# A change to a kernel

A Trainium2 kernel in raw Bass. Each change is traced through the code before it is run; then its result is given, and at the end why.

## The inputs

From the reference program:

~~~python
D_MODEL = 1024
BATCH = 1
SEQ = 512
DEPTH = 2
N_MIXERS = 2
N_SUBLAYERS = 3
ATTN_HEADS = 8
ATTN_HEAD_DIM = D_MODEL // (2 * ATTN_HEADS)
ATTN_V_DIM = 2 * ATTN_HEAD_DIM
Q_BLOCK = 128
NUM_BUCKETS = 32
MAX_DISTANCE = 128
HGRN_EXPAND = 128
HGRN_HEADS = D_MODEL // HGRN_EXPAND
HGRN_FORGET_DIM = HGRN_HEADS * HGRN_EXPAND
HGRN_HEAD_V = D_MODEL // HGRN_HEADS
HGRN_CHUNK = 64
D_FF = 2816
N_ATTN_LAYERS = (DEPTH + 1) // 2
N_HGRN_LAYERS = DEPTH // 2
EPS = 1e-6
DEPTH_2 = 1
GLA_HEADS = 4
GLA_DK = 48
GLA_DV = 96
GLA_GATE_RANK = 16
GLA_GATE_NORM = 16.0
GLA_CHUNK = 64
DSA_HEADS = 6
DSA_DH = 64
IDX_HEADS = 4
IDX_DIM = 32
TOPK_MAX = 256
QUERY_BLOCK = 128
POOL_GROUPS = 4
POOL_GC = 64
POOL_WINDOWS = (2, 4, 8, 16)
REL_BUCKETS = 32
REL_MAX_DIST = 128
GLA_W = GLA_HEADS * GLA_DV
DSA_W = DSA_HEADS * DSA_DH
POOL_W = POOL_GROUPS * POOL_GC
D_MIX = GLA_W + DSA_W + POOL_W
IN_COLS = sum(IN_SIZES)
_drawn_inputs = setup_inputs
def setup_inputs(seed=0):
    out = dict(first_inputs(seed))
    for name, value in second_inputs(seed + 1).items():
        if name != "x":
            out[name + "_2"] = value
    return out
def setup_inputs(seed=0):
    import zlib
    import numpy as np
    out = dict(_drawn_inputs(seed))
    spreads = {}
    factors = {'norm_g': 4.046,
     'attn_q_gain': 8.0,
     'attn_k_gain': 8.0,
     'attn_subln_gain': 8.0,
     'hgrn_out_gain': 25.08,
     'gla_gate_b_2': 18.137,
     'gla_norm_g_2': 22.685,
     'rel_bias_2': 64.0,
     'pool_scale_2': 18.654,
     'norm_g_2': 3.616,
     'gla_gate_w2_2': 3.954}
    for name, (base, spread) in spreads.items():
        noise = np.random.default_rng([zlib.crc32(name.encode()), seed]).standard_normal(out[name].shape)
        drawn = base * np.exp(spread * noise) if base else spread * noise
        out[name] = jnp.asarray(drawn.astype(out[name].dtype))
    for name, factor in factors.items():
        out[name] = (out[name] * factor).astype(out[name].dtype)
    return out
~~~

## The kernel

This version passes the check below. Parts that the changes do not touch are left out, as marked.

~~~python
from contextlib import ExitStack
import concourse.bass as bass
from concourse import mybir
P = 128
T = 512
D = 1024
KD = D // P
TT = T // P
FF = 2816
KF = FF // P
KH = KF // 2
SLOT = KH * P
EPS = 1e-6
HEADS = 8
HD = 64
LEVELS = 7
GH, GK, GV = 4, 48, 96
DH = 6
IH = 4
TOPK = 128
LAMBDA_INIT = 0.2
NEG = -1.0e30
LOW = -3.0e38
ALU = mybir.AluOpType
ACT = mybir.ActivationFunctionType
F32 = mybir.dt.float32
F32R = mybir.dt.float32r
AX_X = mybir.AxisListType.X
SIZES = (("gq", 192), ("gk", 192), ("gv", 384), ("gz", 16), ("ggate", 384), ("dq", 384), ("dk", 384),
# ... lines 30 to 51 left out
SECOND = second_blocks()
NATURAL = ("gv", "dv")
UP, DOWN = 2 * KF, 2 * KD
FIRST = {}
# ... lines 56 to 60 left out
BLOCKS = _at
def tiles_of(n):
    for f in ("F0", "F1", "F2", "F3"):
        if FIRST[f] + UP <= n < FIRST[f] + UP + DOWN:
            return KH
    return 9 if n >= FIRST["OUT"] else KD
class Line:
    def __init__(self, eng, own):
        self.eng, self.own, self.count, self.last, self.i, self.per = eng, own, {}, None, None, {}
    def __call__(self, ins, sem=None):
        sem = sem or self.own
        ins.then_inc(sem, 1)
        self.count[sem.name] = self.count.get(sem.name, 0) + 1
        self.last = sem
        return ins
    def value(self, sem):
        n = self.count.get(sem.name, 0)
        per = self.per.get(sem.name, 0)
        return self.i * per + n if self.i is not None and per else n
    def settle(self):
        if self.last is not None:
            self.eng.wait_ge(self.last, self.value(self.last))
# ... lines 83 to 96 left out
def program(nc, x, c, ada_w, ada_b, norm_g, ffn_w_in, ffn_w_down, attn_w_qkv, attn_w_o, attn_q_gain,
# ... lines 98 to 101 left out
    with ctx:
        def sb(name, shape, dt=F32, where=ctx):
            return where.enter_context(nc.sbuf_tensor(name, shape, dt))
        def sem(name):
            return ctx.enter_context(nc.semaphore(name))
# ... lines 107 to 112 left out
        ada = sb("ada", [P, 4, D])
        ada_sum = sb("ada_sum", [P, D])
        ident = sb("ident", [P, P])
        ones = sb("ones", [P, P])
# ... lines 117 to 120 left out
        cact = sb("cact", [P, KD])
# ... lines 122 to 124 left out
        sumsq = sb("sumsq", [P, T])
# ... lines 126 to 128 left out
        tmp = sb("tmp", [P, 4, T])
# ... lines 130 to 161 left out
        masks = sb("masks", [P, 8, P], F32, ph)
        hE, hqE, hkE, hP = (ada[:, i, :].rearrange("p (a n) -> p a n", n=T) for i in range(4))
        heG, hqG = tmp[:, 2, :], tmp[:, 3, :]
        hkd = sb("hkd", [P, T], F32, ph)
        hkn = sb("hkn", [P, T], F32, ph)
        hst = (rows[:, 0, :], rows[:, 1, :], hkn[:, 3 * P:4 * P])
        ho = ada_sum[:, 0:T]
        zero = ada_sum[:, T:2 * T]
        reset = ada_sum[:, 0:T]
        ph.close()
        ph = ExitStack()
# ... lines 173 to 181 left out
        s2 = sb("s2", [P, 3, 1, T], F32, ph)
        spare = ada[:, :, :].rearrange("p a (b n) -> p (a b) n", n=T)
        work, at2 = spare[:, 0:6, :], spare[:, 6:8, :]
        o2 = ada_sum[:, :].rearrange("p (a n) -> p a n", n=T)
        gE = s2[:, :, 0, :]
        poolw = sb("poolw", [P, 2, P], F32, ph)
# ... lines 188 to 194 left out
        B = [ctx.enter_context(nc.psum_tensor(f"bank{i}", [P, T], F32)) for i in range(8)]
        bias_dram = nc.dram_tensor("bias_scratch", (2, 8, P, 640), F32)
# ... lines 197 to 201 left out
        used = sem("used")
        ada_used = sem("ada_used")
        ada_done = sem("ada_done")
        setup = sem("setup")
        setup2 = sem("setup2")
# ... lines 207 to 212 left out
        sum_ready = sem("sum_ready")
        rms_ps = sem("rms_ps")
        rstd_ready = sem("rstd_ready")
        t_ready = sem("t_ready")
        hhi_ready = sem("hhi_ready")
# ... lines 218 to 295 left out
        def norm_col(i, j):
            return cols[:, 0, 8 * i + j:8 * i + j + 1]
        C_C, C_HG, C_LB, C_SUB, C_PS, C_QG, C_KG, C_GB, C_GN, C_AB = 64, 72, 80, 88, 89, 91, 92, 93, 95, 96
        L_EPS, L_ONE, L_NLAM, L_ZERO = 0, 1, 2, 3
# ... lines 300 to 313 left out
        def plus(i, per, base):
            return base if i is None else i * per + base
        HORDER = [("q", j) for j in range(8)] + [("v", j) for j in range(8)] + \
                 [("g", j) for j in range(8)] + [("f", j) for j in range(8)]
        HCOL = {"q": 0, "f": 1, "v": 2, "g": 3}
        FFN = (("F0", 0, 0, 3, 6), ("F1", 0, 1, 9, 9), ("F2", 1, 0, 0, 0), ("F3", 1, 1, 0, 0))
        def landings(n):
            total = 0
            for m in range(n % 4, n + 1, 4):
                if m >= FIRST["OUT"]:
                    total += 2
                elif m >= FIRST["P2"]:
                    total += len(SECOND[m - FIRST["P2"]][2])
                else:
                    total += 1
            return 16 * total
        def tmp_out(t):
            return tmp[:, 2 * (t % 2):2 * (t % 2) + 2, :]
        def load_ada(pool, q, kk, l, col, i=None):
            if q or kk >= 4:
                pool.wait_ge(ada_used, plus(i, 8, 8 * q + kk - 3))
            pool.dma_start(ada[:, kk % 4, :], ada_v[l, kk, :, col])\
                .then_inc((ada_landed if q < 3 else ada_landed_sw)[kk % 4], 16)
        def ada_loads(pool, q0, parts):
            with pool.Fori(0, parts) as i:
                for kk in range(8):
                    load_ada(pool, q0, kk, q0 // 9, bass.ds(plus(i, D, (q0 % 9) * D), D), i)
        def hgrn_pool(pool, line):
            g = nc.gpsimd
# ... lines 343 to 366 left out
        def level_at(n):
            return n // LEVELS * (LEVELS + 1) + n % LEVELS + 1
        def pv_h(h):
            return HEADS * TT + h
        def bias_tiles(act, dst, m, heads):
            src = bass.AP(tensor=bias_dram, offset=m * 8 * P * 640 + P - 1, ap=[[639, P], [P * 640, heads], [1, T]])
            act.dma_start(dst, src).then_inc(toep_in, 16)
        def split_hi(act, line, n, i=None):
            if n >= BLOCKS:
                return
            k = tiles_of(n)
            base = landings(n)
            act.wait_ge(landed[n % 4], plus(i, 16, base))
            if n >= 2:
                act.wait_ge(used, plus(i, 4, n - 1))
            if k == 9:
                line(nc.scalar.activation(w_hi[0:GV, n % 2, 0:GH * P], raw[0:GV, n % 4, 0:GH * P], ACT.Copy))
                line(nc.scalar.activation(w_hi[:, n % 2, GH * P:9 * P], raw[:, n % 4, GH * P:9 * P], ACT.Copy), hi_ready)
            else:
                line(nc.scalar.activation(w_hi[:, n % 2, 0:k * P], raw[:, n % 4, 0:k * P], ACT.Copy), hi_ready)
        def split_lo(dve, line, n, i=None):
            if n >= BLOCKS:
                return
            k = tiles_of(n)
            dve.wait_ge(hi_ready, plus(i, 4, n + 1))
            if k == 9:
                line(nc.vector.tensor_tensor(w_lo[0:GV, n % 2, 0:GH * P], raw[0:GV, n % 4, 0:GH * P],
                                             w_hi[0:GV, n % 2, 0:GH * P].bitcast(F32), ALU.subtract))
                line(nc.vector.tensor_tensor(w_lo[:, n % 2, GH * P:9 * P], raw[:, n % 4, GH * P:9 * P],
                                             w_hi[:, n % 2, GH * P:9 * P].bitcast(F32), ALU.subtract), lo_ready)
            else:
                line(nc.vector.tensor_tensor(w_lo[:, n % 2, 0:k * P], raw[:, n % 4, 0:k * P],
                                             w_hi[:, n % 2, 0:k * P].bitcast(F32), ALU.subtract), lo_ready)
        def residual_dve(dve, line, n, j, i=None):
            jj = plus(i, 2, j)
            dve.wait_ge(used, plus(i, 4, n + 1))
            bank = B[j % 2]
            xj = xT[:, bass.ds(jj, 1), :].rearrange("p a n -> p (a n)") if i is not None else xT[:, j, :]
            gc = gate_col[:, bass.ds(jj, 1)] if i is not None else gate_col[:, j:j + 1]
            line(nc.vector.scalar_tensor_tensor(out=xj, in0=bank[:, :], scalar=gc, in1=xj,
                                                op0=ALU.mult, op1=ALU.add), x_ready)
            dve.wait_ge(sq_ready, line.value(x_ready))
            line(nc.vector.tensor_tensor(sumsq[:, :], sumsq[:, :], sq[:, :], ALU.add), sum_ready)
        def residual_act(act, line, count, j, i=None):
            jj = plus(i, 2, j)
            act.wait_ge(x_ready, plus(i, 2, count))
            xj = xT[:, bass.ds(jj, 1), :].rearrange("p a n -> p (a n)") if i is not None else xT[:, j, :]
            line(nc.scalar.activation(sq[:, :], xj, ACT.Square), sq_ready)
        def product(pe, n, out_ap, xs, i=None, waits=None, rows_of=None):
# ... lines 416 to 428 left out
        H_TILES = [(h_hi[:, k, :], h_lo[:, k, :]) for k in range(KD)]
# ... lines 430 to 455 left out
        def norm_pe(pe, m):
            pe.wait_ge(sum_ready, KD * (m + 1))
            nc.tensor.matmul(B[5][:, :], ones[:, :], sumsq[:, :], start=True, stop=True).then_inc(rms_ps, 1)
        def norm_act(act, line, m, after):
            nc.scalar.preload_act_table_set("natural_log_exp_and_others")
            act.wait_ge(rms_ps, m + 1)
            line(nc.scalar.activation(lnt[:, :], B[5][:, :], ACT.Ln, bias=eps_c, scale=1.0 / D))
            line.settle()
            line(nc.scalar.activation(rstd[:, :], lnt[:, :], ACT.Exp, scale=-0.5), rstd_ready)
            if after:
                nc.scalar.preload_act_table(after)
            if m == 7:
                return
            for j in range(KD):
                act.wait_ge(t_ready, KD * m + j + 1)
                shift = mod[:, 24 * m + j:24 * m + j + 1] if m < 6 else small[:, 7:8]
                line(nc.scalar.activation(h_hi[:, j, :], tmp[:, j % 4, :], ACT.Identity, bias=shift), hhi_ready)
        def norm_dve(dve, line, m):
            if m < 6:
                line(nc.vector.tensor_scalar(scale_col[:, :], mod[:, 24 * m + 8:24 * m + 16], 1.0, None, ALU.add))
                line(nc.vector.tensor_scalar(gate_col[:, :], mod[:, 24 * m + 16:24 * m + 24],
                                             1.0 if m % 3 == 1 else 0.5, None, ALU.mult))
                line.settle()
                line(nc.vector.tensor_tensor(scale_col[:, :], scale_col[:, :], cols[:, 0, 8 * m:8 * m + 8], ALU.mult))
            else:
                line(nc.vector.tensor_copy(scale_col[:, :], cols[:, 0, 8 * m:8 * m + 8]))
                line(nc.vector.memset(gate_col[:, :], 1.0))
            dve.wait_ge(rstd_ready, m + 1)
            line(nc.vector.memset(sumsq[:, :], 0.0))
            line.settle()
            if m == 7:
                return
            def lower(j):
                dve.wait_ge(hhi_ready, KD * m + j + 1)
                shift = mod[:, 24 * m + j:24 * m + j + 1] if m < 6 else small[:, 7:8]
                line(nc.vector.scalar_tensor_tensor(out=h_lo[:, j, :], in0=tmp[:, j % 4, :], scalar=shift,
                                                    in1=h_hi[:, j, :].bitcast(F32), op0=ALU.add,
                                                    op1=ALU.subtract), h_ready)
            for j in range(KD):
                if j >= 4:
                    dve.wait_ge(h_ready, KD * m + j - 3)
                line(nc.vector.scalar_tensor_tensor(out=tmp[:, j % 4, :], in0=xT[:, j, :],
                                                    scalar=scale_col[:, j:j + 1], in1=rstd[:, :],
                                                    op0=ALU.mult, op1=ALU.mult), t_ready)
                if j:
                    lower(j - 1)
            lower(KD - 1)
        NORM_OF = {"F0": 0, "QKV": 1, "F1": 2, "F2": 3, "HIN": 4, "F3": 5, "P2": 6}
        RES_OF = {"F0": 1, "WO": 2, "F1": 3, "F2": 4, "HO": 5, "F3": 6, "OUT": 7}
        def ffn_pe(pe, name, fidx, q0, parts):
            n0 = FIRST[name]
            hb = KD * NORM_OF[name]
            def up(n, i, m, with_ada):
                for s in range(2):
                    pe.wait_ge(g_ready, plus(i, 2, 1 + KF * fidx + 2 * m + s))
                    for b in range(2):
                        product(pe, n + 2 * s + b, B[2 * s + b][:, :], H_TILES, i,
                                (h_ready, hb + 1) if s == b == 0 else None)
                if with_ada:
                    ada_pe(pe, q0 + m, i)
            if parts:
                with pe.Fori(0, parts) as i:
                    up(n0, i, 0, True)
            with pe.Fori(0, KF // 2 - parts) as i:
                up(n0 + 4 * parts, i, parts, False)
            pe.wait_ge(g_ready, 2 + KF * (fidx + 1))
            xb = KD * RES_OF[name]
            with pe.Fori(0, KD // 2) as i:
                for s in range(2):
                    pe.wait_ge(x_ready, plus(i, 2, xb + s - 1))
                    bank = B[s][:, :]
                    for b in range(2):
                        n = n0 + UP + 2 * s + b
                        pe.wait_ge(lo_ready, plus(i, 4, n + 1))
                        for k in range(KH):
                            f = b * KH + k
                            wh, wl = w_hi[:, n % 2, k * P:(k + 1) * P], w_lo[:, n % 2, k * P:(k + 1) * P]
                            nc.tensor.matmul(bank, wh, g_hi[:, f, :], start=(f == 0), stop=False)
                            nc.tensor.matmul(bank, wh, g_lo[:, f, :], start=False, stop=False)
                            last = nc.tensor.matmul(bank, wl, g_hi[:, f, :], start=False, stop=(f == KF - 1))
                        last.then_inc(used, 1)
        def ada_pe(pe, q, i=None):
            pe.wait_ge(ada_used, plus(i, 8, 8 * q + 8))
            for j in range(KD):
                col = B[4][:, bass.ds(plus(i, 8, 8 * q + j), 1)] if i is not None else B[4][:, 8 * q + j:8 * q + j + 1]
                last = nc.tensor.matmul(col, ada_sum[:, j * P:(j + 1) * P], ones[:, 0:1], start=True, stop=True)
            last.then_inc(ada_done, 1)
        def ada_dve(dve, line, q, kk, i=None):
            if q < 3:
                dve.wait_ge(ada_landed[kk % 4], 16 * (2 * q + kk // 4 + 1))
            else:
                dve.wait_ge(ada_landed_sw[kk % 4], plus(i, 32, 16 * (2 * (q - 3) + kk // 4 + 1)))
            if kk == 0:
                if q or i is not None:
                    dve.wait_ge(ada_done, plus(i, 1, q))
                line(nc.vector.tensor_scalar(ada_sum[:, :], ada[:, 0, :], cact[:, 0:1], None, ALU.mult), ada_used)
            else:
                dve.wait_ge(ada_used, plus(i, 8, 8 * q + kk))
                line(nc.vector.scalar_tensor_tensor(out=ada_sum[:, :], in0=ada[:, kk % 4, :],
                                                    scalar=cact[:, kk:kk + 1], in1=ada_sum[:, :],
                                                    op0=ALU.mult, op1=ALU.add), ada_used)
        def ada_take(dve, line, q0, parts):
            dve.wait_ge(ada_done, q0 + parts)
            a, b = 8 * q0, 8 * (q0 + parts)
            m = min(b, P)
            if a < m:
                line(nc.vector.tensor_tensor(mod[:, a:m], B[4][:, a:m], cols[:, 1, a:m], ALU.add))
            if b > P:
                line(nc.vector.tensor_tensor(mod[:, P:b], B[4][:, P:b], cols[:, 0, C_AB:C_AB + b - P], ALU.add))
            line.settle()
        def ffn_act(act, line, name, fidx, parts):
            n0 = FIRST[name]
            def up(n, i, m):
                for s in range(2):
                    split_hi(act, line, n + 2 * s + 1, i)
                    split_hi(act, line, n + 2 * s + 2, i)
                    f0 = KF * fidx + 2 * m + s
                    act.wait_ge(used, plus(i, 4, n + 2 * s + 2))
                    if f0:
                        act.wait_ge(gt_ready, plus(i, 2, f0))
                    line(nc.scalar.activation(sq[:, :], B[2 * s][:, :], ACT.Silu), silu_ready)
                    act.wait_ge(gt_ready, plus(i, 2, f0 + 1))
                    fi = g_hi[:, bass.ds(plus(i, 2, 2 * m + s), 1), :].rearrange("p a n -> p (a n)")
                    line(nc.scalar.activation(fi, tmp[:, s, :], ACT.Copy), ghi_ready)
            if n0 == 0:
                up(n0, None, 0)
            k = 1 if n0 == 0 else 0
            line.loop(k, KF // 2 - 1, lambda i: up(n0 + 4 * k, i, k), ((hi_ready, 4), (silu_ready, 2), (ghi_ready, 2)))
            up(n0 + 4 * (KF // 2 - 1), None, KF // 2 - 1)
            xb = KD * RES_OF[name]
            def down(n, i, m):
                for s in range(2):
                    split_hi(act, line, n + 2 * s + 1, i)
                    split_hi(act, line, n + 2 * s + 2, i)
                    residual_act(act, line, xb + 2 * m + s + 1, 2 * m + s, i)
            line.loop(0, KD // 2 - 1, lambda i: down(n0 + UP, i, 0), ((hi_ready, 4), (sq_ready, 2)))
            down(n0 + UP + 4 * (KD // 2 - 1), None, KD // 2 - 1)
        def ffn_dve(dve, line, name, fidx, q0, parts):
            n0 = FIRST[name]
            def up(n, i, m, with_ada):
                for s in range(2):
                    split_lo(dve, line, n + 2 * s + 1, i)
                    if with_ada:
                        for kk in ((0, 1, 2), (5, 6, 7))[s]:
                            ada_dve(dve, line, q0 + m, kk, i)
                    split_lo(dve, line, n + 2 * s + 2, i)
                    f0 = KF * fidx + 2 * m + s
                    dve.wait_ge(silu_ready, plus(i, 2, f0 + 1))
                    dve.wait_ge(g_ready, plus(i, 2, f0 + 2))
                    line(nc.vector.tensor_tensor(tmp[:, s, :], sq[:, :], B[2 * s + 1][:, :], ALU.mult), gt_ready)
                    if with_ada:
                        for kk in ((3, 4), ())[s]:
                            ada_dve(dve, line, q0 + m, kk, i)
                    dve.wait_ge(ghi_ready, plus(i, 2, f0 + 1))
                    f = bass.ds(plus(i, 2, 2 * m + s), 1)
                    line(nc.vector.tensor_tensor(g_lo[:, f, :].rearrange("p a n -> p (a n)"), tmp[:, s, :],
                                                 g_hi[:, f, :].rearrange("p a n -> p (a n)").bitcast(F32),
                                                 ALU.subtract), g_ready)
            per = ((lo_ready, 4), (gt_ready, 2), (g_ready, 2))
            line.loop(0, parts, lambda i: up(n0, i, 0, True), per + ((ada_used, 8),))
            line.loop(parts, KF // 2 - 1, lambda i: up(n0 + 4 * parts, i, parts, False), per)
            up(n0 + 4 * (KF // 2 - 1), None, KF // 2 - 1, False)
            if parts:
                ada_take(dve, line, q0, parts)
            def down(n, i, m):
                for s in range(2):
                    split_lo(dve, line, n + 2 * s + 1, i)
                    split_lo(dve, line, n + 2 * s + 2, i)
                    residual_dve(dve, line, n + 2 * s + 1, 2 * m + s, i)
            line.loop(0, KD // 2 - 1, lambda i: down(n0 + UP, i, 0), ((lo_ready, 4), (x_ready, 2), (sum_ready, 2)))
            down(n0 + UP + 4 * (KD // 2 - 1), None, KD // 2 - 1)
        def back_pe(pe, name, ybase, tiles, rows_of=None, pair=None):
            xb = KD * RES_OF[name]
            for j in range(KD):
                if j >= 2:
                    pe.wait_ge(x_ready, xb + j - 1)
                if j == 0:
                    pe.wait_ge(y_ready, ybase)
                xs = [tuple(half[0:(rows_of[k] if rows_of else P)] for half in (pair or y_pair)(k)) for k in range(tiles)]
                product(pe, FIRST[name] + j, B[j % 2][:, :], xs, rows_of=rows_of)
        def back_act(act, line, name):
            for j in range(KD):
                split_hi(act, line, FIRST[name] + j + 1)
                residual_act(act, line, KD * RES_OF[name] + j + 1, j)
        def back_dve(dve, line, name):
            for j in range(KD):
                split_lo(dve, line, FIRST[name] + j + 1)
                residual_dve(dve, line, FIRST[name] + j, j)
        def score_bank(u, comps, cc):
            return B[3 + (cc if comps == 2 else u % 2)]
        def rows_pe(pe, base, heads, comps, q_of, k_of, v_of, o_rows, ready, extra):
            n = heads * TT
            at = at1 if comps == 2 else at2
            def step(u):
                if u < n:
# ... lines 651 to 657 left out
                    for cc in range(comps):
                        last = nc.tensor.matmul(score_bank(u, comps, cc)[:, 0:w], q_of(h, cc)[:, i * P:(i + 1) * P],
                                                k_of(h, cc)[:, 0:w], start=True, stop=True)
                    last.then_inc(S_ps, 1)
                if 2 <= u < n + 2:
# ... lines 663 to 689 left out
        def a_of(comps):
            return s1 if comps == 2 else s2
        def m_col(u, cc):
            return small[:, 24 + 2 * (u % 3) + cc:25 + 2 * (u % 3) + cc]
        def l_col(u, cc):
            return small[:, 32 + 2 * (u % 3) + cc:33 + 2 * (u % 3) + cc]
# ... lines 696 to 741 left out
            def step(u):
                if u < n:
                    maxima(u)
                if 1 <= u < n + 1:
                    weights(u - 1)
                for lag, f in extra:
                    if u >= lag and u - lag < n and (u - lag) % TT == TT - 1:
                        f((u - lag) // TT)
# ... lines 750 to 774 left out
        DRAIN = 10
        def head_out_act(act, line, m, osb, osq, pv):
            act.wait_ge(pv_done, pv)
            if m:
                act.wait_ge(o_ss, m)
                act.wait_ge(y_t, m)
            line(nc.scalar.activation(osb, B[6][:, :], ACT.Copy))
            line(nc.scalar.activation(osq, B[6][:, :], ACT.Square), o_sq)
        def head_rs_act(act, line, m, bank, ors):
            act.wait_ge(o_ss, m + 1)
            if m:
                act.wait_ge(y_t, m)
            line(nc.scalar.activation(ors, bank[:, :], ACT.Ln, bias=eps_c, scale=1.0 / P))
            line.settle()
            line(nc.scalar.activation(ors, ors, ACT.Exp, scale=-0.5), o_rs)
        def head_hi_act(act, line, m, hi, y):
            act.wait_ge(y_t, m + 1)
            line(nc.scalar.activation(hi, y, ACT.Copy), y_hi)
        def head_out_dve(dve, line, m, osb, gain, ors, y, gate=None, y1=None):
            dve.wait_ge(o_rs, m + 1)
            dve.wait_ge(y_ready, m)
            if gate is None:
                line(nc.vector.scalar_tensor_tensor(out=y, in0=osb, scalar=gain, in1=ors,
                                                    op0=ALU.mult, op1=ALU.mult), y_t)
            else:
                line(nc.vector.scalar_tensor_tensor(out=y1, in0=osb, scalar=gain, in1=ors,
                                                    op0=ALU.mult, op1=ALU.mult))
                line.settle()
                line(nc.vector.tensor_tensor(y, y1, gate, ALU.mult), y_t)
        def head_lo_dve(dve, line, m, hi, lo, y):
            dve.wait_ge(y_hi, m + 1)
            line(nc.vector.tensor_tensor(lo, y, hi.bitcast(F32), ALU.subtract), y_ready)
        O2 = 2 * HEADS + GH
        STEP_AT = (0, 1, 3, 4)
        def passes(heads, blocks, steps_at):
            out, u = [], 0
            for g in range(heads + 1):
                for half in range(2 * blocks):
                    b = g * blocks + half // 2 if g < heads else None
                    st = None
                    if g and half in steps_at:
                        st, u = u, u + 1
                    out.append((b, half % 2, st))
            return out
        def attention_pe(pe):
            n0 = FIRST["QKV"]
            def sums(h):
                pe.wait_ge(o_sq, h + 1)
                if h:
                    pe.wait_ge(o_rs, h)
                nc.tensor.matmul(B[7][:, :], ones[:, :], osq1[:, :], start=True, stop=True).then_inc(o_ss, 1)
            def aux(b):
                pe.wait_ge(headsq, b + 1)
                if b:
                    pe.wait_ge(headrs, b)
                if b % 3 < 2:
                    nc.tensor.matmul(B[2][:, :], halves[:, :], sq[:, :], start=True, stop=True).then_inc(headss, 1)
                else:
                    for c_ in range(TT):
                        s = slice(c_ * P, (c_ + 1) * P)
                        last = nc.tensor.transpose(B[2][:, s], avT[:, s], ident[:, :])
                    last.then_inc(headss, 1)
            def ready(pe, h):
                pe.wait_ge(headn, 2 * h + 2)
                pe.wait_ge(headrs, 3 * h + 3)
# ... lines 840 to 842 left out
            for b, half, st in passes(HEADS, 3, STEP_AT):
                if b is not None:
                    if half == 0 and b >= 2:
                        pe.wait_ge(headsq, b - 1)
                    product_part(pe, n0 + b, B[b % 2], half, (h_ready, KD + 1) if b == 0 else None)
                    if half == 0 and b:
                        aux(b - 1)
                if b is None and st == TT * (HEADS - 1):
                    aux(3 * HEADS - 1)
                if st is not None:
                    step(st)
            for u in range(HEADS * TT, HEADS * TT + DRAIN):
# ... lines 855 to 870 left out
            def copy(b):
                h = b // 3
                act.wait_ge(used, n0 + b + 1)
                if b:
                    act.wait_ge(headss, b)
                if h >= 2:
                    act.wait_ge(S_ps, TT * (h - 1))
                if b % 3 < 2:
                    line(nc.scalar.activation((aq, ak)[b % 3][:, h % 2, :], B[b % 2][:, :], ACT.Copy))
                    line(nc.scalar.activation(sq[:, :], B[b % 2][:, :], ACT.Square), headsq)
                else:
                    line(nc.scalar.activation(avT[:, :], B[b % 2][:, :], ACT.Copy), headsq)
# ... lines 883 to 901 left out
            def norm(b):
                if b % 3 == 2:
                    return
                dst = (aq, ak)[b % 3][:, (b // 3) % 2, :]
                gain = qg_c if b % 3 == 0 else cols[:, 0, C_KG:C_KG + 1]
                dve.wait_ge(headrs, b + 1)
                line(nc.vector.scalar_tensor_tensor(out=dst, in0=dst, scalar=gain, in1=rstd[:, :],
                                                    op0=ALU.mult, op1=ALU.mult), headn)
# ... lines 910 to 924 left out
        def value_in(act, line, m, bank):
            if m >= 2:
                act.wait_ge(vt_ps, m - 1)
            line(nc.scalar.activation(tmp[:, m % 2, :], bank[:, :], ACT.Copy), epi_free)
        def value_turn(pe, m, copied):
            pe.wait_ge(epi_free, copied)
            if m >= 2:
                pe.wait_ge(vt_out, m - 1)
            for c_ in range(TT):
                s = slice(c_ * P, (c_ + 1) * P)
                last = nc.tensor.transpose(B[6 + m % 2][:, s], tmp[:, m % 2, s], ident[:, :])
            last.then_inc(vt_ps, 1)
        def value_out(act, line, m, dst):
            act.wait_ge(vt_ps, m + 1)
            line(nc.scalar.activation(dst, B[6 + m % 2][:, :].rearrange("p (t n) -> p t n", n=P), ACT.Copy), vt_out)
        def hin_pe(pe):
            n0 = FIRST["HIN"]
            for b, (kind, j) in enumerate(HORDER):
                if 4 <= b < 28:
                    pe.wait_ge(epi_free, b - 3)
                elif b >= 28:
                    pe.wait_ge(f_arg, b - 27)
                product(pe, n0 + b, B[b % 4][:, :], H_TILES, waits=(h_ready, KD * 4 + 1) if b == 0 else None)
                if b and HORDER[b - 1][0] == "v":
                    value_turn(pe, HORDER[b - 1][1], b)
# ... lines 950 to 1007 left out
        def hgrn_pe(pe):
# ... lines 1009 to 1028 left out
            def output(h, v):
                n = h * nlev + v
                if v == 0:
                    if h:
                        pe.wait_ge(o_sq, HEADS + h)
                    nc.tensor.matmul(B[6][:, :], ones[:, :], zero[:, :], start=True, stop=False, skip_group_check=True)
                pe.wait_ge(lv_P, n + 1)
                for c_ in range(TT):
                    s = slice(c_ * P, (c_ + 1) * P)
                    last = nc.tensor.matmul(B[6][:, s], hv[:, c_, h * P:(h + 1) * P], hP[:, n % 2, s],
                                            start=False, stop=False, skip_group_check=True)
                last.then_inc(lv_O, 1)
            for h in range(HEADS):
# ... lines 1042 to 1070 left out
                if h:
                    pe.wait_ge(o_rs, HEADS + h)
                nc.tensor.matmul(B[7][:, :], ones[:, :], sq[:, :], start=True, stop=True).then_inc(o_ss, 1)
        def hgrn_act(act, line):
            def finish_a(h):
                head_out_act(act, line, HEADS + h, ho[:, :], sq[:, :], pv_h(h) + 1)
                head_rs_act(act, line, HEADS + h, B[7], rstd[:, :])
            def finish_b(h):
                head_hi_act(act, line, HEADS + h, h_hi[:, h, :], tmp[:, 0, :])
# ... lines 1080 to 1111 left out
            def dist(h, v):
                n = h * LEVELS + v
                if n >= 2:
                    dve.wait_ge(lv_k, n - 1)
                    dve.wait_ge(lv_q, n - 1)
                half = 1 << v
                Gv = hG[:, h, :].rearrange("p (b w) -> p b w", w=2 * half)
                ref = Gv[:, :, half - 1:half].broadcast_to((P, T // (2 * half), 2 * half))
                line(nc.vector.tensor_tensor(hE[:, n % 2, :].rearrange("p (b w) -> p b w", w=2 * half), Gv, ref,
                                             ALU.subtract), lv_D)
            def query(h, v):
                n = h * LEVELS + v
                dve.wait_ge(lv_E, n + 1)
                if n >= 2:
                    dve.wait_ge(lv_S, level_at(n - 2))
                line(nc.vector.tensor_tensor(hqE[:, n % 2, :], hq[:, h, :], hE[:, n % 2, :], ALU.mult), lv_q)
            def mask(h, v):
                n = h * nlev + v
                dve.wait_ge(lv_S, n + 1)
                if n >= 2:
                    dve.wait_ge(lv_O, n - 1)
                m = masks[:, v:v + 1, :].broadcast_to((P, TT, P))
                line(nc.vector.tensor_tensor(hP[:, n % 2, :].rearrange("p (c t) -> p c t", t=P),
                                             B[n % 2][:, :].rearrange("p (c t) -> p c t", t=P), m, ALU.mult), lv_P)
            def finish(h):
                head_out_dve(dve, line, HEADS + h, ho[:, :], cols[:, 0, C_HG + h:C_HG + h + 1], rstd[:, :], tmp[:, 0, :],
                             hg[:, h, :], tmp[:, 1, :])
                head_lo_dve(dve, line, HEADS + h, h_hi[:, h, :], h_lo[:, h, :], tmp[:, 0, :])
# ... lines 1140 to 1167 left out
        GATES = ("ggate", "dgate", "pgate")
# ... lines 1169 to 1201 left out
        def y_pair(k):
            return (h_hi[:, k, :], h_lo[:, k, :]) if k < KD else (y8_hi[:, :], y8_lo[:, :])
        def y_act(act, line, m, tile, r=P):
            act.wait_ge(y_t, m + 1)
            line(nc.scalar.activation(y_pair(tile)[0][0:r], tmp[0:r, 0, :], ACT.Copy), y_hi)
        def y_dve(dve, line, m, tile, r=P):
            dve.wait_ge(y_hi, m + 1)
            hi, lo = y_pair(tile)
            line(nc.vector.tensor_tensor(lo[0:r], tmp[0:r, 0, :], hi[0:r].bitcast(F32), ALU.subtract), y_ready)
        def values_before(b):
            return HEADS + sum(kind in NATURAL for kind, _, _ in SECOND[:b])
        def second_pe(pe):
# ... lines 1214 to 1230 left out
            for t in range(2):
# ... lines 1232 to 1257 left out
                for r in range(2):
# ... lines 1259 to 1275 left out
                    if h:
                        pe.wait_ge(o_rs, M2 + h)
                    t_.matmul(B[3][:, :], ones[0:GV, :], sq[0:GV, :], start=True, stop=True).then_inc(o_ss, 1)
            for t in range(2):
                pe.wait_ge(pl_d, t + 1)
                t_.matmul(B[2][:, :] if t else B[5][:, :], poolw[:, t, :], work[:, 4 + t, :],
                          start=True, stop=True).then_inc(pl_y, 1)
            pe.wait_ge(y_ready, M2 + GH + 2)
            for i in range(1, TT):
# ... lines 1285 to 1368 left out
            def out_pair(h):
                if h % 2 == 0:
                    return
                act.wait_ge(pv_done, PV2 + GH + TT * (h + 1))
                act.wait_ge(y_t, M2 + GH + 2 + h // 2)
                line(s_.activation(o2[:, (h // 2) % 2, :], B[6][:, :], ACT.Copy), o_sq)
            def hi_pair(h):
                if h % 2:
                    y_act(act, line, M2 + GH + 2 + h // 2, 4 + h // 2)
# ... lines 1378 to 1380 left out
        def second_dve(dve, line):
            v_ = nc.vector
            n0 = FIRST["P2"]
            for b in range(len(SECOND)):
                split_lo(dve, line, n0 + b + 1)
            dve.wait_ge(gl_z, 1)
            dve.wait_ge(phase_const, 2)
# ... lines 1388 to 1499 left out
            def gate_pair(h):
                if h % 2 == 0:
                    return
                m = M2 + GH + 2 + h // 2
                dve.wait_ge(o_sq, O2 + h // 2 + 1)
                dve.wait_ge(y_ready, m)
                line(v_.tensor_tensor(tmp[:, 0, :], o2[:, (h // 2) % 2, :], z["dgate"][:, h // 2, :], ALU.mult), y_t)
            def lo_pair(h):
                if h % 2:
                    y_dve(dve, line, M2 + GH + 2 + h // 2, 4 + h // 2)
# ... lines 1510 to 1513 left out
        def _(sp):
            sp.dma_start(x_rows[:, :, :], x[0].rearrange("(t p) d -> p t d", p=P)).then_inc(setup2, 16)
            def slot(n, k):
                return raw[:, n % 4, 0:k * P].rearrange("p (k n) -> p k n", n=P)
            def load(n, src, i=None, k=KD):
                if n >= 4 or i is not None:
                    sp.wait_ge(lo_ready, plus(i, 4, n - 3))
                sp.dma_start(slot(n, k), src).then_inc(landed[n % 4], 16)
            for q in range(3):
                for kk in range(8):
                    load_ada(sp, q, kk, 0, slice(q * D, (q + 1) * D))
            def feed_forward(name, l, s, q0, parts):
                n0 = FIRST[name]
                def up(n, i, m, with_ada):
                    for b in range(4):
                        col = bass.ds(plus(i, 2 * P, m * 2 * P + (b // 2) * P + (b % 2) * FF), P)
                        load(n + b, up_v[l, s, :, :, col], i)
                k = 0
                if n0 == 0:
                    up(0, None, 0, True)
                    k = 1
                if parts > k:
                    with sp.Fori(0, parts - k) as i:
                        up(n0 + 4 * k, i, k, True)
                    k = parts
                with sp.Fori(0, KF // 2 - k) as i:
# ... lines 1540 to 1543 left out
            def plain(name, view, count, width=None):
                with sp.Fori(0, count // 4) as i:
                    for b in range(4):
                        load(FIRST[name] + b, view[:, :, bass.ds(plus(i, 4 * P, b * P), P)], i)
# ... lines 1548 to 1556 left out
            for b, (kind, j) in enumerate(HORDER):
                col = HCOL[kind] * D + j * P
                load(FIRST["HIN"] + b, hin_v[0][:, :, col:col + P])
            plain("HO", ho_v[0], KD)
            feed_forward(*FFN[3])
            extra = 0
            for b, (kind, t, pieces) in enumerate(SECOND):
                n = FIRST["P2"] + b
                sp.wait_ge(lo_ready, n - 3)
                for m, (col, width, at) in enumerate(pieces):
                    sp.dma_start(slot(n, KD)[:, :, at:at + width],
                                 in2_v[0][:, :, col:col + width]).then_inc(landed[n % 4], 16)
            for j in range(KD):
                n = FIRST["OUT"] + j
# ... lines 1571 to 1583 left out
        def _(pool):
# ... lines 1585 to 1592 left out
            line.settle()
            line(g.memset(ones[:, :], 1.0))
            line.settle()
            line(g.memset(halves[:, :], 0.0))
# ... lines 1597 to 1615 left out
            def small_load(dst, src):
                pool.dma_start(dst, src).then_inc(setup, 16)
# ... lines 1618 to 1638 left out
            small_load(lamb[:, :, :], attn_lambda[0].rearrange("(a r) d -> a r d", a=1).broadcast_to((P, 4, HD)))
            ada_loads(pool, 3, 6)
            ada_loads(pool, 9, 9)
            hgrn_pool(pool, line)
            pool.wait_ge(used, FIRST["P2"])
            second_pool(pool, line)
        @block.scalar
        def _(act):
            line = Line(act, act_own)
            s = nc.scalar
            act.wait_ge(const_ready, 1)
            act.wait_ge(cols_ready, 1)
            line(s.activation(cact[:, :], cols[:, 0, C_C:C_C + 8], ACT.Silu), cact_ready)
            act.wait_ge(cols_ready, 2)
            nc.scalar.preload_act_table_set("natural_log_exp_and_others")
            line(s.activation(small[:, 44:46], small[:, 42:44], ACT.Exp), cact_ready)
            line(s.activation(small[:, 48:56], small[:, 8:16], ACT.Exp), cact_ready)
            act.wait_ge(bias_sb, 4)
            for m, heads in ((0, HEADS), (1, DH)):
                act.dma_start(bias_dram.ap()[m, 0:heads, :, :],
                              bias_row[0:heads, m:m + 1, :].broadcast_to((heads, P, 640))).then_inc(bias_out, 16)
            for j in range(KD):
                act.wait_ge(x_ready, j + 1)
                line(s.activation(sq[:, :], xT[:, j, :], ACT.Square), sq_ready)
            norm_act(act, line, 0, ACT.Silu)
            split_hi(act, line, 0)
            act.wait_ge(bias_out, 32)
            ffn_act(act, line, "F0", 0, 6)
            norm_act(act, line, 1, None)
            bias_tiles(act, toep1[:, :, :], 0, HEADS)
            attention_act(act, line)
            back_act(act, line, "WO")
            norm_act(act, line, 2, ACT.Silu)
            ffn_act(act, line, "F1", 1, 9)
            norm_act(act, line, 3, ACT.Silu)
            ffn_act(act, line, "F2", 2, 0)
            norm_act(act, line, 4, None)
            act.dma_start(masks[:, :, :], level_masks.rearrange("p (l t) -> p l t", t=P)).then_inc(toep_in, 16)
            hin_act(act, line)
            hgrn_act(act, line)
            back_act(act, line, "HO")
            norm_act(act, line, 5, ACT.Silu)
            ffn_act(act, line, "F3", 3, 0)
            norm_act(act, line, 6, None)
            second_act(act, line)
            back_act(act, line, "OUT")
            norm_act(act, line, 7, None)
            for t in range(TT):
                act.wait_ge(fin_ps, t + 1)
                if t >= 2:
# ... lines 1689 to 1692 left out
        def _(dve):
# ... lines 1694 to 1703 left out
            line(v.tensor_scalar(qg_c, cols[:, 0, C_QG:C_QG + 1], HD ** -0.5, None, ALU.mult))
            line(v.tensor_scalar(subg_c, cols[:, 0, C_SUB:C_SUB + 1], 1.0 - LAMBDA_INIT, None, ALU.mult))
            for col in (41, 46):
                line(v.memset(small[:, col:col + 1], 0.0), g_ready)
            line.settle()
            line(v.memset(small[:, 47:48], 0.0), cols_ready)
            for m, heads in ((0, HEADS), (1, DH)):
                dve.wait_ge(bias_ps, 2 * m + 1)
                line(v.tensor_copy(bias_row[0:heads, m, 0:T], B[0 + m][0:heads, :]), bias_sb)
                dve.wait_ge(bias_ps, 2 * m + 2)
                line(v.tensor_copy(bias_row[0:heads, m, T:640], B[2 + m][0:heads, 0:P]), bias_sb)
            dve.wait_ge(cact_ready, 3)
            line(v.tensor_tensor(small[:, 56:57], small[:, 45:46], small[:, 44:45], ALU.subtract))
            line(v.reciprocal(small[:, 16:24], small[:, 48:56]))
            line.settle()
            line(v.tensor_scalar(nlam_c, small[:, 56:57], LAMBDA_INIT, None, ALU.subtract))
            line(v.tensor_tensor(small[:, 48:56], small[:, 48:56], small[:, 16:24], ALU.mult))
            line.settle()
            line(v.tensor_tensor(lb_c, small[:, 48:56], small[:, 48:56], ALU.subtract))
            line.settle()
            line(v.tensor_scalar(lb1_c, lb_c, -1.0, 1.0, ALU.mult, ALU.add))
            for j in range(KD):
                dve.wait_ge(x_turned, j + 1)
                line(v.tensor_copy(xT[:, j, :], B[j % 4][:, :]), x_ready)
                dve.wait_ge(sq_ready, j + 1)
                line(v.tensor_tensor(sumsq[:, :], sumsq[:, :], sq[:, :], ALU.add), sum_ready)
            for q in range(3):
                for kk in range(8):
                    ada_dve(dve, line, q, kk)
            ada_take(dve, line, 0, 3)
            norm_dve(dve, line, 0)
            split_lo(dve, line, 0)
            dve.wait_ge(bias_out, 32)
            ffn_dve(dve, line, "F0", 0, 3, 6)
            norm_dve(dve, line, 1)
            attention_dve(dve, line)
            back_dve(dve, line, "WO")
            norm_dve(dve, line, 2)
            ffn_dve(dve, line, "F1", 1, 9, 9)
            norm_dve(dve, line, 3)
            ffn_dve(dve, line, "F2", 2, 0, 0)
            norm_dve(dve, line, 4)
            hin_dve(dve, line)
            hgrn_dve(dve, line)
            back_dve(dve, line, "HO")
            norm_dve(dve, line, 5)
            ffn_dve(dve, line, "F3", 3, 0, 0)
            norm_dve(dve, line, 6)
            second_dve(dve, line)
            back_dve(dve, line, "OUT")
            norm_dve(dve, line, 7)
            for j in range(KD):
                line(v.scalar_tensor_tensor(out=xT[:, j, :], in0=xT[:, j, :], scalar=scale_col[:, j:j + 1],
                                            in1=rstd[:, :], op0=ALU.mult, op1=ALU.mult), fin_t)
        @block.tensor
        def _(pe):
# ... lines 1760 to 1764 left out
            for m, heads in ((0, HEADS), (1, DH)):
                rb = table[:, 640 + 8 * m:640 + 8 * m + heads]
                t.matmul(B[0 + m][0:heads, :], rb, table[:, 0:T], start=True, stop=True).then_inc(bias_ps, 1)
                t.matmul(B[2 + m][0:heads, 0:P], rb, table[:, T:640], start=True, stop=True).then_inc(bias_ps, 1)
            pe.wait_ge(bias_sb, 4)
            pe.wait_ge(setup2, 16)
# ... lines 1771 to 1805 left out
def bucket_table():
    import math
    import numpy as np
    dist = 511 - np.arange(640)
    d = np.maximum(dist, 0)
    large = 16 + (np.log(np.maximum(d, 1).astype(np.float32) / 16) / math.log(128 / 16) * 16).astype(np.int32)
    bucket = np.where(d < 16, d, np.minimum(large, 31))
    bucket = np.where(dist < 0, 32, bucket)
    return (np.arange(33)[:, None] == bucket[None, :]).astype(np.float32)
def halving_masks():
    import numpy as np
    s, t = np.arange(128)[:, None], np.arange(128)[None, :]
    m = np.zeros((128, 8, 128), np.float32)
    for v in range(7):
        half = 1 << v
        m[:, v, :] = (s // (2 * half) == t // (2 * half)) & (s % (2 * half) < half) & (t % (2 * half) >= half)
    m[:, 7, :] = s == t
    return m.reshape(128, 1024)
def window_counts():
    import numpy as np
    w = np.array([[2, 4], [8, 16]], np.float32)
    out = np.zeros((128, 2, 16), np.float32)
    for t in range(2):
        for g in range(2):
            out[64 * g:64 * g + 64, t, :] = 1.0 / np.minimum(np.arange(16) + 1, w[t, g])
    return out
_INS = ['x', 'c', 'ada_w', 'ada_b', 'norm_g', 'ffn_w_in', 'ffn_w_down', 'attn_w_qkv', 'attn_w_o', 'attn_q_gain',
# ... lines 1833 to 1835 left out
def kernel(**inputs):
# ... lines 1837 to 1844 left out
    for name, a in feeds:
        arrays[f"in_{name}"] = a
        args.append(nc.dram_tensor(f"in_{name}", a.shape, _mybir.dt.from_np(a.dtype), kind="ExternalInput").ap())
    args.append(nc.dram_tensor("out_0", (1, T, D), F32, kind="ExternalOutput").ap())
# ... lines 1849 to 1852 left out
~~~

## The check

Each version is built for the chip and then run in the instruction-level simulator with its race detector on. The run must end, and the outputs must be finite and agree with the reference within bounds. A version can fail by a data race, a semaphore race, a deadlock, NaN or inf, wrong values, a read of memory that it has not written, or a refusal by the build. The simulator fills memory that was never written with NaN and refuses most reads of bytes that still belong to an earlier tile.

## Change 1, to the kernel above

~~~diff
--- before.py
+++ after.py
@@ -480,9 +480,10 @@
             else:
                 line(nc.vector.tensor_copy(scale_col[:, :], cols[:, 0, 8 * m:8 * m + 8]))
                 line(nc.vector.memset(gate_col[:, :], 1.0))
+            dve.wait_ge(rms_ps, m + 1)
+            line(nc.vector.memset(sumsq[:, :], 0.0))
+            line.settle()
             dve.wait_ge(rstd_ready, m + 1)
-            line(nc.vector.memset(sumsq[:, :], 0.0))
-            line.settle()
             if m == 7:
                 return
             def lower(j):
@@ -538,21 +539,26 @@
             pe.wait_ge(ada_used, plus(i, 8, 8 * q + 8))
             for j in range(KD):
                 col = B[4][:, bass.ds(plus(i, 8, 8 * q + j), 1)] if i is not None else B[4][:, 8 * q + j:8 * q + j + 1]
-                last = nc.tensor.matmul(col, ada_sum[:, j * P:(j + 1) * P], ones[:, 0:1], start=True, stop=True)
+                last = nc.tensor.matmul(col, ada_total(q)[:, j * P:(j + 1) * P], ones[:, 0:1], start=True, stop=True)
             last.then_inc(ada_done, 1)
+        def ada_total(q):
+            return tmp[:, 0:2, :].rearrange("p a n -> p (a n)") if q == 1 else ada_sum[:, :]
         def ada_dve(dve, line, q, kk, i=None):
+            total = ada_total(q)
             if q < 3:
                 dve.wait_ge(ada_landed[kk % 4], 16 * (2 * q + kk // 4 + 1))
             else:
                 dve.wait_ge(ada_landed_sw[kk % 4], plus(i, 32, 16 * (2 * (q - 3) + kk // 4 + 1)))
             if kk == 0:
-                if q or i is not None:
+                if q == 2:
+                    dve.wait_ge(ada_done, 1)
+                elif q > 2:
                     dve.wait_ge(ada_done, plus(i, 1, q))
-                line(nc.vector.tensor_scalar(ada_sum[:, :], ada[:, 0, :], cact[:, 0:1], None, ALU.mult), ada_used)
+                line(nc.vector.tensor_scalar(total, ada[:, 0, :], cact[:, 0:1], None, ALU.mult), ada_used)
             else:
                 dve.wait_ge(ada_used, plus(i, 8, 8 * q + kk))
-                line(nc.vector.scalar_tensor_tensor(out=ada_sum[:, :], in0=ada[:, kk % 4, :],
-                                                    scalar=cact[:, kk:kk + 1], in1=ada_sum[:, :],
+                line(nc.vector.scalar_tensor_tensor(out=total, in0=ada[:, kk % 4, :],
+                                                    scalar=cact[:, kk:kk + 1], in1=total,
                                                     op0=ALU.mult, op1=ALU.add), ada_used)
         def ada_take(dve, line, q0, parts):
             dve.wait_ge(ada_done, q0 + parts)
@@ -1660,8 +1666,8 @@
             for j in range(KD):
                 act.wait_ge(x_ready, j + 1)
                 line(s.activation(sq[:, :], xT[:, j, :], ACT.Square), sq_ready)
+            split_hi(act, line, 0)
             norm_act(act, line, 0, ACT.Silu)
-            split_hi(act, line, 0)
             act.wait_ge(bias_out, 32)
             ffn_act(act, line, "F0", 0, 6)
             norm_act(act, line, 1, None)
@@ -1725,14 +1731,15 @@
             for j in range(KD):
                 dve.wait_ge(x_turned, j + 1)
                 line(v.tensor_copy(xT[:, j, :], B[j % 4][:, :]), x_ready)
+                ada_dve(dve, line, 0, j)
                 dve.wait_ge(sq_ready, j + 1)
                 line(v.tensor_tensor(sumsq[:, :], sumsq[:, :], sq[:, :], ALU.add), sum_ready)
-            for q in range(3):
+            for q in (1, 2):
                 for kk in range(8):
                     ada_dve(dve, line, q, kk)
+            split_lo(dve, line, 0)
             ada_take(dve, line, 0, 3)
             norm_dve(dve, line, 0)
-            split_lo(dve, line, 0)
             dve.wait_ge(bias_out, 32)
             ffn_dve(dve, line, "F0", 0, 3, 6)
             norm_dve(dve, line, 1)
~~~

### Trace

1. The diff, in order.
 - `norm_dve`: the `sumsq` memset and `line.settle()` move ahead of the `rstd_ready` wait and are gated by `rms_ps >= m + 1`.
 - `ada_pe`: the stationary operand becomes `ada_total(q)`, which is `tmp[:, 0:2, :]` for q = 1 and `ada_sum` otherwise. Bank B[4] and `ada_done` are kept.
 - `ada_dve`: the accumulator becomes `total`. The `ada_done` wait at kk = 0 becomes none for q = 0 and 1, 1 for q = 2, and unchanged for q > 2.
 - Scalar program: `split_hi(0)` precedes `norm_act(0)` (`raw`, `w_hi`, `landed[0]`, `hi_ready`).
 - Vector program: `ada_dve(0, j)` enters the x loop, q runs over 1 and 2 afterwards, and `split_lo(0)` precedes `ada_take`.

2. `norm_dve`, m = 0. The reader of `sumsq` is `nc.tensor.matmul(B[5][:, :], ones[:, :], sumsq[:, :], start=True, stop=True).then_inc(rms_ps, 1)`. The increment sits on the matmul, and the Trainium skill's PSUM page says engine-attached updates fire on completion, so rms_ps = 1 means that the read has finished. PE first waited `sum_ready, KD * (m + 1)` = 8, so the last sum has landed as well. At m = 3 the wait is 4 against `norm_act`'s own `rms_ps, m + 1` = 4, and at m = 7 it is 8. Counts agree.

3. Does `scale_col` still settle? For m < 6 the final multiply increments own, the memset increments own, and `line.settle()` waits for the total on own; both are covered before the first use of `scale_col[:, j:j + 1]`. For m >= 6 the copy and the `gate_col` memset are covered in the same way. `rstd` is first read after the retained `rstd_ready` wait. At m = 7 the return still follows both waits. The next add into `sumsq` comes after the settled memset.

4. Operand legality. `tmp = sb("tmp", [P, 4, T])` is F32; two rows of 512 are contiguous, so the view is [128, 1024], 4 KiB per partition, with the shape and dtype of `ada_sum`. Slices of 128 columns are a legal fp32 stationary operand. Inputs `ada` and `tmp` both start at partition 0, so the different-quadrant hazard does not arise. `ada_total` is defined after `ada_pe` in the same scope and is looked up at call time.

5. Do both engines choose the same accumulator? On DVE the q = 1 calls are the printed setup loop. In the FFN code q is `q0 + m`, with q0 = 3 or 9, so it is never 1. The setup calls of `ada_pe` lie in the omitted lines 1771 to 1805. Every printed call that executes passes a loop `i`, yet `ada_pe` keeps the branch `B[4][:, 8 * q + j:8 * q + j + 1]` for `i` None, which fits setup calls with a Python q of 0, 1, 2. The lines themselves are not visible.

6. `ada_done` by hand. q = 0 fills `ada_sum`, reaching ada_used = 8. PE waits `8 * q + 8` = 8, multiplies, ada_done = 1. q = 1 fills `tmp`, ada_used 9 to 16, with no earlier PE reader of `tmp`. q = 2, kk = 0 waits ada_done >= 1: PE's read of `ada_sum` for q = 0 is over, and that is the only hazard. PE reads `tmp` after ada_used = 16 and `ada_sum` after 24. F0 uses q = 3 with `plus(i, 1, 3)`: on its first trip ada_done >= 3, so q = 2's reading is done; on trip 5 it is 8, the fill of q = 7 having been read. PE alone increments `ada_done`, so no other increment can satisfy the wait.

7. Is `tmp` free early and late? Late: `norm_dve(0)` writes `tmp` only after `ada_take` waits `ada_done, 0 + 3`, so PE has finished with q = 1. Early: could a setup buffer alias `tmp`? `x_rows` and `table` are read by PE; DVE passed bias_ps = 4 and `x_turned` = 8 before q = 1. `bias_row` is read by DMA until bias_out = 32, a wait that follows `norm_dve(0)`. The passing kernel already writes all of `tmp` before that wait, so an alias there would already be unordered. No printed line gives another early user of `tmp`.

8. x loop, first trip: x_turned >= 1, copy, x_ready = 1, then `ada_dve(0, 0)` waits `ada_landed[0]` >= 16, one of SP's four ungated loads. `cact` is ready through the earlier `cact_ready, 3` wait. Then sq_ready >= 1, which ACT supplies from x_ready alone. Trip j = 4: `ada_landed[0]` >= 32; SP issued that load after ada_used >= 4 - 3 = 1. Trip 7: `ada_landed[3]` >= 32, needing ada_used >= 4. All are available.

9. Does the inserted instruction disturb `sumsq` or `sq`? Copy j still follows sum j-1 on the DVE queue, ACT still waits for x_ready j+1 before rewriting `sq`, and DVE still waits for sq_ready before the sum. The inserted instruction touches only `ada`, `cact` and `ada_sum`. Its own RAW is covered by `dve.wait_ge(ada_used, plus(i, 8, 8 * q + kk))`, 7 on the last trip.

10. Could `ada_sum` be overwritten too early, now that trip 0 writes it? PE's table matmuls have ended by bias_ps = 4, which DVE waited on. The `x_rows` tile holds 4 by 1024 floats, too large for `ada_sum`. The printed aliases (`ho`, `zero`, `reset`, `o2`) belong to later phases.

11. `split_hi(0)` before the norm. It waits `landed[0]` >= 16. SP issues that load after all 24 `ada` loads, the last waiting ada_used >= 16 + 7 - 3 = 20, that is, q = 2, kk = 3. DVE reaches it with ada_done = 1. If PE runs `norm_pe(0)` first, it needs sum_ready = 8, whose ACT squares all precede `split_hi`. If PE runs `ada_pe` first, it needs only ada_used. Neither order forms a cycle.

12. `split_lo(0)` waits hi_ready >= 1, which ACT gives without `rms_ps` or `rstd`. It then raises lo_ready = 1, and SP's load n = 4 waits for `n - 3` = 1, after both readers of raw slot 0. `w_hi` is now written earlier, but landed[0] implies ada_used = 20, so the x loop is over and PE's reads of `table` and `x_rows` are complete. `hi_ready` and `lo_ready` still enter the F0 loops at 1.

13. Banks. PE may write B[4] while DVE reads B[0] to B[3] and ACT reads B[5]: distinct banks. `ada_take` reads B[4] after ada_done = 3, before F0's `ada_pe`, whose sums follow on DVE. Each column group is a single `start=True, stop=True` matmul, so clearing the bank's bits costs no accumulation.

14. No step yields a fault. The riskiest access is q = 1's accumulation in `tmp`. Its end is closed by `dve.wait_ge(ada_done, q0 + parts)` in `ada_take`, and the reuse of `ada_sum` is closed by `dve.wait_ge(ada_done, 1)`. What remains uncertain is the omitted PE setup order and any unseen alias. The forecast is a pass.

Verdict before the run: it passes the check (chance of passing: 89 in 100).

### Result

The version passed the check.

## Why change 1 passed

A near version deadlocked:

~~~text
DeadlockException: Deadlock detected!
simulate(): machine quiescent with 54 timeline(s) still parked — deadlock:
  core 0 I-14167: parked on SemWait { wait: SyncWait { sync_type: semaphore, id: 115, ant_name: Some("ada_used"), wait_mode: sem_ge_reg, wait_value: None, wait_reg: Some("Pool_tmp_943") }, receive_overhead_ns: 8 }
  core 0 I-1453: parked on SemWait { wait: SyncWait { sync_type: semaphore, id: 100, ant_name: Some("landed0"), wait_mode: sem_ge_imm, wait_value: Some(16), wait_reg: None }, receive_overhead_ns: 8 }
[cut]
~~~

From that version to this one:

~~~diff
--- before.py
+++ after.py
@@ -1735,8 +1735,8 @@
                 dve.wait_ge(sq_ready, j + 1)
                 line(v.tensor_tensor(sumsq[:, :], sumsq[:, :], sq[:, :], ALU.add), sum_ready)
-            split_lo(dve, line, 0)
             for q in (1, 2):
                 for kk in range(8):
                     ada_dve(dve, line, q, kk)
+            split_lo(dve, line, 0)
             ada_take(dve, line, 0, 3)
             norm_dve(dve, line, 0)
~~~

The change could most easily have broken at the placement of `split_lo(dve, line, 0)`. That call waits `dve.wait_ge(hi_ready, plus(i, 4, n + 1))`, here 1. ACT supplies it from `split_hi`, after `act.wait_ge(landed[n % 4], plus(i, 16, base))`, here `landed[0]` >= 16.

SP issues block 0's load only after its 24 `load_ada` calls. All but the first four of those are gated by `pool.wait_ge(ada_used, plus(i, 8, 8 * q + kk - 3))`, and the last asks for 16 + 7 - 3 = 20. Only DVE's `ada_dve` raises `ada_used`, so the split must follow its 20th update. The passing version calls it after `for q in (1, 2):`, when all 24 are issued.

The near version called it before that loop, with `ada_used` at 8. SP could pass q = 1, kk = 3 (wait 8) but not kk = 4 (wait 9). DVE thus waited on ACT, ACT on the load, SP on DVE. The message prints I-1453 parked on `landed0` >= 16, likely ACT's split, and I-14167 on `ada_used` through `Pool_tmp_943`, likely the Pool loader, also starved. The DVE and SP waits are not in the printed part. The deciding rule comes from the code: SP and DVE each reach their waits in program order.

On a chip. No chip run of this version is shown, and a pass in the simulator leaves that open.

The trace in hindsight. The forecast was right. Step 11 decided it: it recounts the wait of 20 that precedes block 0's load, though no step says outright that DVE's split stands after the 20th update in program order. Step 14 named the `tmp` accumulation as riskiest, while the near run failed over the split's position.

Step 12 is false in "still enter the F0 loops at 1" for `hi_ready`: ACT first runs `up(n0, None, 0)`, which adds four splits, so its loop starts with 5. `lo_ready` does reach DVE's F0 call at 1.

Steps 5, 7 and 10 left open the PE setup calls and unseen aliases. The pass settles these for the simulator run only.

To carry over. When a wait is hoisted ahead of work on the same engine, follow its producer back through the DMA queue and check that no earlier transfer there waits for the work now placed behind the wait.
